# A change to a kernel

A Trainium2 kernel in raw Bass. Each change is traced through the code before it is run; then its result is given, and at the end why.

## The inputs

From the reference program:

~~~python
D_MODEL = 1024
BATCH = 1
SEQ = 128
DEPTH = 2
DEC_BATCH = 1
DEC_SEQ = 512
PAST_LEN = 128
GRID_W = 64
N_EVEN = (DEPTH + 1) // 2
N_ODD = DEPTH // 2
EPS = 1e-6
Q_BLOCK = 128
ROPE_BASE = 10000.0
B_HEADS = 8
B_KV_HEADS = 2
B_HEAD_DIM = 64
A_HEADS = 4
A_QK_DIM = 64
A_V_DIM = 128
A_CHUNK = 64
EVEN_IN = B_HEADS * B_HEAD_DIM + 2 * B_KV_HEADS * B_HEAD_DIM + A_HEADS * (2 * A_QK_DIM + 2 * A_V_DIM) + 4 * A_HEADS
EVEN_MIX = B_HEADS * B_HEAD_DIM + A_HEADS * A_V_DIM
C_HEADS = 8
C_Q_LORA = 384
C_KV_LORA = 256
C_NOPE = 64
C_ROPE = 32
C_V = 64
D_RNN = 512
RG_BLOCKS = 8
RG_BW = D_RNN // RG_BLOCKS
RG_C = 8.0
CONV_W = 4
CONV_LEFT = 2
ODD_IN = C_Q_LORA + C_KV_LORA + C_ROPE + 2 * D_RNN
ODD_MIX = C_HEADS * C_V + D_RNN
N_EXPERTS = 16
EXPERT_FF = 512
EC_CAPACITY = 2
kernel_name = 'hybrid_diffusion_prefix_step'
~~~

The reference program's inputs, by name, type and shape:

~~~text
x_prompt: float32 [1, 128, 1024]
x_sample: float32 [1, 512, 1024]
state_mlstm_C: float32 [1, 1, 2, 4, 64, 128]
state_mlstm_n: float32 [1, 1, 2, 4, 64]
state_mlstm_m: float32 [1, 1, 2, 4]
cache_gqa_k: float32 [1, 1, 128, 2, 64]
cache_gqa_v: float32 [1, 1, 128, 2, 64]
cache_mla_ckv: float32 [1, 1, 128, 256]
cache_mla_krope: float32 [1, 1, 128, 32]
state_rglru_h: float32 [1, 1, 2, 512]
c: float32 [1, 1024]
c_ctx: float32 [1024]
norm1_w: float32 [2, 1024]
norm2_w: float32 [2, 1024]
final_norm_w: float32 [1024]
ada_w: float32 [2, 1024, 6144]
ada_b: float32 [2, 6144]
ev_w_in: float32 [1, 1024, 2320]
ev_w_out: float32 [1, 1024, 1024]
gqa_q_norm: float32 [1, 64]
gqa_k_norm: float32 [1, 64]
mlstm_gate_b: float32 [1, 16]
mlstm_norm_w: float32 [1, 512]
od_w_in: float32 [1, 1024, 1696]
od_w_out: float32 [1, 1024, 1024]
mla_q_norm: float32 [1, 384]
mla_kv_norm: float32 [1, 256]
mla_w_uq: float32 [1, 384, 768]
mla_w_ukv: float32 [1, 256, 1024]
rg_conv_w: float32 [1, 4, 512]
rg_conv_b: float32 [1, 512]
rg_wa: float32 [1, 2, 8, 64, 64]
rg_ba: float32 [1, 2, 512]
rg_wx: float32 [1, 2, 8, 64, 64]
rg_bx: float32 [1, 2, 512]
rg_lambda: float32 [1, 2, 512]
router_w: float32 [2, 1024, 16]
exp_w_gate: float32 [2, 16, 1024, 512]
exp_w_up: float32 [2, 16, 1024, 512]
exp_w_down: float32 [2, 16, 512, 1024]
~~~

## The kernel

This version passes the check below. Parts that the changes do not touch are left out, as marked.

~~~python
import math
from contextlib import ExitStack
import concourse.bass as bass
from concourse import mybir
F32 = mybir.dt.float32
# ... lines 6 to 11 stand in the diff
P = 128
D = 1024
KD = D // P
NS, NP = 512, 128
NT = NS + NP
TILES = NT // P
ST = NS // P
PT = ST
EPS = 1e-6
BH, BKV, BD = 8, 2, 64
AH, AQ, AV = 4, 64, 128
EVEN_IN = BH * BD + 2 * BKV * BD + AH * (2 * AQ + 2 * AV) + 4 * AH
C_QB, C_KB, C_VB = 0, BH * BD, (BH + BKV) * BD
C_QA = C_VB + BKV * BD
C_KA = C_QA + AH * AQ
C_VA = C_KA + AH * AQ
C_OA = C_VA + AH * AV
# ... lines 29 to 34 left out
NE, FF = 16, 512
# ... lines 36 to 38 left out
class Steps:
    def __init__(self, eng, sem):
        self.eng, self.sem, self.n = eng, sem, 0
    def __call__(self, ins):
        self.n += 1
        ins.then_inc(self.sem, 1)
        return self.n
    def wait(self):
        self.eng.wait_ge(self.sem, self.n)
    def link(self, ins):
        self(ins)
        self.wait()
# ... lines 51 to 65 left out
def build(nc, A, O):
    ctx = ExitStack()
    with ctx:
        place = {}
# ... lines 70 to 76 left out
        def sem(name):
            in_use.append(nc.alloc_semaphore(name))
            return in_use[-1]
# ... lines 80 to 83 left out
        def dram(name, shape):
            return nc.dram_tensor(name, shape, F32, kind="Internal").ap()
# ... lines 86 to 89 left out
        xT = sb("xT", [P, KD, NT])
        xr = sb("xr", [P, TILES, D])
        proj = sb("proj", [P, TILES, EVEN_IN])
        ident = sb("ident", [P, P])
        small = sb("small", [P, 640])
        hold = sb("hold", [P, 2, D])
        psum = ctx.enter_context(nc.psum_tensor("psum", [P, 8, 512], F32))
        def bank(n, w=512):
            return psum[:, n, 0:w]
        holdf = hold[:, :, :].rearrange("p a b -> p (a b)")
        ringf = ring[:, :, :].rearrange("p a b -> p (a b)")
        projf = proj[:, :, :].rearrange("p a b -> p (a b)")
        ring_r, xT_r, xr_r = rounded("ring", 6 * 4096), rounded("xT", KD * NT), rounded("xr", TILES * D)
# ... lines 103 to 154 left out
                def _(pe):
                    pe.wait_ge(s["consts"], 16 * 3)
                    pe.transpose(bank(0)[:, 0:2 * KD], c_rows[0:2 * KD, :], ident[0:2 * KD, 0:2 * KD]).then_inc(s["cT"], 1)
                    pe.wait_ge(s["silu"], 1)
                    for k in range(KD):
                        pe.wait_ge(s_in[k], 16)
                        mm = piece_product(pe, 0, k, bufs[k], (6, 7))
                    mm.then_inc(s["done"], 1)
                @block.scalar
                def _(act):
                    act.wait_ge(s["cT"], 1)
                    act.activation(cT, bank(0)[:, 0:2 * KD], ACT.Silu).then_inc(s["silu"], 1)
                @block.vector
                def _(dve):
                    own = Steps(dve, s["own"])
                    dve.wait_ge(s["bias"], 16 * GRP)
                    dve.wait_ge(s["done"], 1)
                    chunk_rows(dve, own, 0, (6, 7))
                    dve.sem_inc(s["rows"], 1)
        def project(l, x_in, weights, w_in, units, pieces, late):
# ... lines 175 to 179 left out
            else:
                place = [ring[:, 1, i * D:(i + 1) * D] for i in range(4)] + [ring[:, 2, 0:D]]
            shift, scale, nw = place[0:4:2], place[1:4:2], place[4]
            junk = psum[:, 6:8, :].rearrange("p a n -> p (a n)")
            ssq = small[:, 0:TILES]
# ... lines 185 to 196 left out
            with nc.Block(f"project_{l}") as block:
# ... lines 198 to 240 left out
                def _(pe):
                    for what, n in plan:
# ... lines 243 to 250 left out
                        elif what == "unit":
                            st, mv, w, _, wi, need = units[n]
# ... lines 253 to 266 left out
                def _(act):
                    def root(t):
# ... lines 269 to 287 left out
                def _(dve):
                    own = Steps(dve, s["own"])
# ... lines 290 to 304 left out
                    for what, n in plan:
# ... lines 306 to 310 left out
                        elif what == "piece" and n % KD == KD - 1:
# ... lines 312 to 314 left out
                            dve.wait_ge(s[f"bias{c % 2}"], 16 * GRP * (m // 2 + 1))
                            chunk_rows(dve, mown, c, (6, 7))
                            dve.sem_inc(s["rows"], 1)
                @block.gpsimd
                def _(pool):
                    pool.wait_ge(s["mods"], 16 * 3)
                    for t in range(TILES):
                        if t == ST:
                            pool.wait_ge(s["mods_ctx"], 16 * 2)
                        pool.wait_ge(s["scaled"], t + 1)
                        pool.tensor_tensor(xm[:, t % 2, :], xm[:, t % 2, :], shift[t // ST], ALU.add).then_inc(s["xm"], 1)
                    late(pool, s["late"])
# ... lines 327 to 332 left out
        sc = Carve(ringf, 2 * 4096)
        qT = sc(BKV, BH // BKV, NT)
        kT = sc(NT + P)
        vctx = sc(BKV * BD)
        ML_AT = sc.at
        mqT, mkT = sc(2, NT), sc(2, NT)
        vaug = sc(TILES, AH, AV + 1)
        cols = sc(4, 2, TILES, AH)
        dec = sc(2, 2, TILES)
        carry = sc(2, 2, AV + 1)
        carryp = sc(2, 2, AV + 1)
        masks = sc(2, P)
        sel = sc(AH, P)
# ... lines 346 to 351 stand in the diff
                                             "rot", "qk", "kcache", "out", "m_t", "m_c", "q_t", "q_c", "rows", "c_t", "ex", "exd")}
            cs = Carve(xT[:, :, :].rearrange("p k n -> p (k n)"))
            sq = cs(TILES, 640)
            rotb = Carve(ringf, ROT_AT)(ST, 640)
            gb = small[:, 192:208]
            ssq, rs = small[:, 0:50], small[:, 64:114]
            L = cs(2, NT)[0:4]
            tabs, wqk = cs(ST, 2, BD), cs(2, BD)
            Bc = holdf[0:4, 0:2 * NT].rearrange("p (d n) -> p d n", d=2)
            hc = Carve(ringf, 0)
            a_, M, W1, EN = (hc(2, NT)[0:4] for _ in range(4))
            G = Carve(ringf, 4 * NT)(4, NT)[0:4]
# ... lines 364 to 374 left out
            with nc.Block("prepare_even") as block:
                @block.sync
                def _(sp):
                    st = A["state_mlstm_C"][0, 0]
# ... lines 379 to 424 left out
                def _(dve):
                    own = Steps(dve, s["own"])
# ... lines 427 to 471 left out
                    for step in range(ST + 1):
                        for d in range(2):
                            t = PT if step == ST else ORDER[d][step]
                            lo, hi = t * P, (t + 1) * P
                            if d == 0:
                                src, dst, end = a_[:, 0, lo:hi], M[:, 0, lo:hi], hi - 1
                            else:
                                stop = lo - 1 if lo else None
                                src, dst, end = a_[:, 1, hi - 1:stop:-1], M[:, 1, hi - 1:stop:-1], lo
# ... lines 481 to 495 left out
                    dve.sem_inc(s["ex"], 1)
# ... lines 497 to 500 left out
                    dve.sem_inc(s["ex"], 1)
# ... lines 502 to 505 left out
                def _(act):
# ... lines 507 to 510 left out
                    act.sem_inc(s["sq"], 1)
# ... lines 512 to 518 left out
                    for n in range(2 * TILES):
                        act.wait_ge(s["m_t"], n + 1)
                        dst = (mqT, mkT)[n % 2]
# ... lines 522 to 537 left out
                def _(pe):
# ... lines 539 to 556 left out
                    pe.transpose(bank(6, P), rotb[:, 0, 0:P], ident[:, :]).then_inc(s["m_t"], 1)
                    pe.wait_ge(s["own"], 6)
                    for t in range(TILES):
# ... lines 560 to 562 left out
                        for j in range(4):
                            pe.transpose(bank(2 * (t % 2))[:, j * P:(j + 1) * P],
                                         proj[:, t, j * P:(j + 1) * P], ident[:, :])
                        pe.transpose(bank(2 * (t % 2) + 1, P), proj[:, t, 512:640], ident[:, :]).then_inc(s["q_t"], 1)
                    pe.wait_ge(s["ex"], 2)
                    pe.wait_ge(s["m_c"], 2 * TILES + 1)
                    for kind, src in enumerate((a_, W1, EN, WK)):
                        for d in range(2):
                            for t in range(TILES):
                                at = ((kind * 2 + d) * TILES + t) * AH
                                pe.transpose(bank(6)[:, at:at + 4], src[:, d, t * P:(t + 1) * P], ident[0:4, 0:4])
                    for j in range(2):
                        mm = pe.matmul(bank(7)[:, 10 * j:10 * j + 10], selpair[0:4, j, :], decr.rearrange("p d t -> p (d t)"), start=True, stop=True)
# ... lines 576 to 725 stand in the diff
                            with nc.allow_non_contiguous_dma(reason="words"):
                                sp.dma_start(O[3][0, 0, d, r::2].rearrange("j (d e) -> d j e", e=1), carryp[r * 64:r * 64 + 64, d, :, AV:AV + 1]).then_inc(s["h"], 16)
                        with nc.allow_non_contiguous_dma(reason="words"):
                            sp.dma_start(O[4][0, 0, d].rearrange("(h e) -> h e", e=1), mn[:, d, PT:PT + 1]).then_inc(s["h"], 16)
                    sp.wait_ge(s["h"], 16 * 10)
        def attention(name, heads, scale, q_of, k_of, v_of, slots, tmp, extra=None):
            s = {n: sem(f"{name}_{n}") for n in ("s", "max", "p", "sum", "n", "na", "t", "c0", "c1", "o", "out", "own")}
            extra = extra or {}
            NB = 4
            Pb = tmp(NB, NT)
            mx, nb, rsum, rr = (small[:, 300 + 8 * i:300 + 8 * i + NB] for i in range(4))
            units = [(h, t) for h in range(heads) for t in range(TILES)]
# ... lines 738 to 742 left out
            def scores(u):
                b = 2 * (u % 2)
                return psum[:, b:b + 2, 0:HALF] if wide[u] else psum[:, b, 0:P]
# ... lines 746 to 755 left out
            with nc.Block(name) as block:
                @block.sync
                def _(sp):
                    if "sync" in extra:
                        extra["sync"](sp)
                @block.tensor
                def _(pe):
                    def turn(u):
                        h, t = units[u]
                        wait_rows(pe, u)
                        if u >= 1:
                            pe.wait_ge(s["c0"], u)
                            pe.wait_ge(s["c1"], u)
                        for j in range(TILES if wide[u] else 1):
                            mm = pe.transpose(psum[:, 4 + j // 4, (j % 4) * P:(j % 4 + 1) * P], Pb[:, u % NB, j * P:(j + 1) * P], ident[:, :])
                        mm.then_inc(s["t"], 1)
# ... lines 772 to 808 left out
                    own = Steps(dve, s["own"])
# ... lines 810 to 842 left out
                def _(act):
                    if "scalar" in extra:
                        extra["scalar"](act)
                    for i in range(N + NB - 1):
# ... lines 847 to 852 left out
                        if 1 <= i <= N and by_act(i - 1):
                            u = i - 1
                            act.wait_ge(s["sum"], u + 1)
                            act.activation(Pb[:, u % NB, :], Pb[:, u % NB, :], ACT.Copy, scale=rr[:, u % NB:u % NB + 1]).then_inc(s["na"], 1)
                        if i >= NB - 1:
# ... lines 858 to 860 left out
                            if wide[u]:
                                if t == 0 and h >= NSL:
                                    act.wait_ge(s["o"], (h - NSL) // 2 + 1)
                                act.activation(slots[h % NSL][:, 4, t * P:(t + 1) * P], psum[:, 5, 0:P], ACT.Copy).then_inc(s["c1"], 1)
                            else:
                                act.sem_inc(s["c1"], 1)
                @block.gpsimd
                def _(pool):
                    if "gpsimd" in extra:
                        extra["gpsimd"](pool)
                    for u in range(N):
                        if by_act(u):
                            continue
# ... lines 874 to 921 stand in the diff
        def out_loads(l, w_out, s):
            def issue(sp):
                sp.dma_start(wv, w_out.rearrange("(k p) n -> p k n", p=P)).then_inc(s["w"], 16)
                for cond in range(2):
                    sp.dma_start(hold[:, cond, :], mod_rows[l, cond:cond + 1, 2 * D:3 * D].to_broadcast([P, D])).then_inc(s["gm"], 16)
            return issue
        def out_and_route(l, early, after):
            s = {n: sem(f"o{l}_{n}") for n in ("mods", "mm", "gx", "x", "sq", "root", "own", "xm", "turned", "copied",
                                              "lg", "mx", "ex", "aff", "affT", "top", "it", "st", "row0", "row1")}
            cs = Carve(projf)
            mods, nw = cs(2, 2, D), cs(D)
            junk = cs(D)
# ... lines 934 to 939 left out
            ssq, rstd, mxs, sums = small[:, 0:5], small[:, 8:13], small[:, 16:21], small[:, 24:29]
# ... lines 941 to 943 left out
            with nc.Block(f"out_{l}") as block:
                @block.sync
                def _(sp):
                    for cond in range(2):
                        for j in range(2):
                            sp.dma_start(mods[:, cond, j, :], mod_rows[l, cond:cond + 1, (3 + j) * D:(4 + j) * D].to_broadcast([P, D])).then_inc(s["mods"], 16)
                    sp.dma_start(nw, A["norm2_w"][l:l + 1, :].to_broadcast([P, D])).then_inc(s["mods"], 16)
                    with nc.allow_non_contiguous_dma(reason="64-byte rows"):
                        sp.dma_start(rw, A["router_w"][l].rearrange("(k p) e -> p k e", p=P)).then_inc(s["mods"], 16)
# ... lines 953 to 962 left out
                def _(pe):
# ... lines 964 to 970 left out
                    def turn(t):
                        pe.wait_ge(s["xm"], t + 1)
                        for h in range(2):
                            if t >= 1:
                                pe.wait_ge(s["copied"], 2 * (t - 1) + h + 1)
                            for k in range(4):
                                mm = pe.transpose(bank(4 + h)[:, k * P:(k + 1) * P], xm[:, t % 2, (4 * h + k) * P:(4 * h + k + 1) * P], ident[:, :])
                            mm.then_inc(s["turned"], 1)
                    def logits(t):
                        pe.wait_ge(s["copied"], 2 * t + 2)
                        dst = lg[0][:, t * NE:(t + 1) * NE] if t < ST else lg[1]
# ... lines 982 to 1012 left out
                    own = Steps(dve, s["own"])
# ... lines 1014 to 1082 left out
                def _(act):
                    def root(t):
# ... lines 1085 to 1094 left out
                    def exponent(c):
                        act.wait_ge(s["mx"], c + 1)
                        act.activation(soft[:, trunk[c]], soft[:, trunk[c]], ACT.Exp).then_inc(s["ex"], 1)
# ... lines 1098 to 1190 left out
                    def turn(e, q, n, first):
                        pe.wait_ge(s[f"gat{q}"], 16 * n)
                        if not first:
                            pe.wait_ge(s["xL"], 2 * e)
                        for h in range(2):
                            for k in range(4):
                                mm = pe.transpose(bank(h)[:, k * CAP:(k + 1) * CAP], xg[0:CAP, q, 4 * h + k::KD], ident[0:CAP, 0:CAP])
                            mm.then_inc(s["xT"], 1)
# ... lines 1199 to 1352 left out
        ODD_CUTS = [(0, 512), (512, ODD_TOK - 512), (ODD_TOK, 512), (ODD_TOK + 512, 512)]
# ... lines 1354 to 1418 left out
                    own = Steps(act, s["sq"])
# ... lines 1420 to 1443 left out
                    own = Steps(dve, s["own"])
# ... lines 1445 to 1483 left out
                def _(pool):
                    pool.wait_ge(s["krc"], TILES + 1)
                    for h in range(1, CH):
                        pool.tensor_copy(kT2[64:96, h, :], kT2[64:96, 0, :]).then_inc(s["krd"], 1)
# ... lines 1488 to 1536 left out
        def recurrence(prefetch):
# ... lines 1538 to 1542 left out
            R, I = cs(2, 4, CW), cs(2, 4, CW)
# ... lines 1544 to 1558 left out
            units = [(d, kind, f) for d in range(2) for kind in range(2) for f in range(4)]
            with nc.Block("recurrence") as block:
# ... lines 1561 to 1587 left out
                def _(act):
# ... lines 1589 to 1593 left out
                    for u, (d, kind, f) in enumerate(units):
                        act.wait_ge(s["mm"], u + 1)
                        b = 2 * (u % 4)
                        dst = (R, I)[kind]
                        bias = prmcol(("rg_ba", "rg_bx")[kind], 4 * d + f)
# ... lines 1599 to 1604 left out
                    for d in range(2):
                        for f in range(4):
                            sc = sp_[:, 4 * d + f:4 * d + f + 1]
# ... lines 1608 to 1614 left out
                def _(pool):
                    pool.memset(R[:, :, :, NS:CP], 0.0).then_inc(s["pool"], 1)
                    pool.memset(I[:, :, :, NS:CP], 0.0).then_inc(s["pool"], 1)
                    pool.wait_ge(s["pool"], 2)
                    for n in range(8):
                        d, f = n // 4, n % 4
                        pool.wait_ge(s["sg"], 8 * d + 4 + f + 1)
                        pool.tensor_tensor(I[:, d, f, :], I[:, d, f, :], xc[:, f, :], ALU.mult).then_inc(s["y"], 1)
                @block.vector
                def _(dve):
                    own = Steps(dve, s["own"])
# ... lines 1626 to 1670 left out
        def final_norm():
# ... lines 1672 to 1675 left out
            ssq, rstd = small[:, 0:TILES], small[:, 8:8 + TILES]
            with nc.Block("final_norm") as block:
                @block.sync
                def _(sp):
                    for t in range(TILES):
                        sp.dma_start(xr[:, t, :], x_rows[t * P:(t + 1) * P, :]).then_inc(s_x[t], 16)
                    sp.dma_start(nw, A["final_norm_w"].rearrange("(a n) -> a n", a=1).to_broadcast([P, D])).then_inc(s["w"], 16)
                    for t in range(TILES):
                        sp.wait_ge(s["y"], t + 1)
                        dst = O[1][0, t * P:(t + 1) * P, :] if t < ST else O[0][0]
                        sp.dma_start(dst, xr[:, t, :]).then_inc(s["out"], 16)
                    sp.wait_ge(s["out"], 16 * TILES)
                @block.scalar
                def _(act):
                    for t in range(TILES):
                        act.wait_ge(s_x[t], 16)
                        act.activation(junk, xr[:, t, :], ACT.Square, accum_out=ssq[:, t:t + 1]).then_inc(s["sq"], 1)
                        act.wait_ge(s["sq"], t + 1)
                    act.activation(rstd, ssq, ACT.Sqrt, scale=1.0 / D, bias=EPS).then_inc(s["root"], 1)
                @block.vector
                def _(dve):
                    own = Steps(dve, s["own"])
                    dve.wait_ge(s["root"], 1)
                    own.link(dve.reciprocal(rstd, rstd))
                    dve.wait_ge(s["w"], 16)
                    for t in range(TILES):
                        dve.scalar_tensor_tensor(out=xr[:, t, :], in0=xr[:, t, :], scalar=rstd[:, t:t + 1], in1=nw, op0=ALU.mult, op1=ALU.mult).then_inc(s["y"], 1)
        x_in = [sem(f"x_in{t}") for t in range(TILES)]
        start()
        project(0, x_in, even_w, [sem(f"w_in{i}") for i in range(len(even_w))],
                token_units(W_IN_CUTS, even_w, lambda t, c, n: proj[:, t, c:c + n]),
# ... lines 1707 to 1713 stand in the diff
        def even_values(h, t, j):
            g = h // 4
            if t < ST and j == 0:
                return vctx[:, g * 64:g * 64 + 64]
            return proj[:, (j - 1) if t < ST else PT, C_VB + g * 64:C_VB + g * 64 + 64]
        early = {n: sem("e0_" + n) for n in ("w", "gm")}
        tmp = Carve(ringf, ML_AT)
        slots = [proj[:, :, 0:512], proj[:, :, C_QA:C_QA + 512], tmp(TILES, NS), tmp(TILES, NS)]
        attention("gqa", BH, BD ** -0.5, lambda h, t: qT[:, h // 4, h % 4, t * P:(t + 1) * P],
                  even_keys, even_values, slots, tmp, extra={"sync": out_loads(0, A["ev_w_out"][0], early)})
        ready = expert_semaphores(0)
        out_and_route(0, early, lambda sp: [load_expert(sp, 0, 0, 0, n, ready) for n in range(3)])
        experts(0, ready)
        clear_semaphores()
        x_in = [sem(f"x1_in{t}") for t in range(TILES)]
        project(1, x_in, odd_w, [sem(f"w_odd{i}") for i in range(len(odd_w))], odd_units(), [], odd_zeros)
# ... lines 1730 to 1736 left out
        early = {n: sem("e1_" + n) for n in ("w", "gm")}
        recurrence(out_loads(1, A["od_w_out"][0], early))
        ready = expert_semaphores(1)
# ... lines 1740 to 1742 left out
def tables():
# ... lines 1744 to 1756 left out
    masks = np.stack([np.where(s_ <= t_, 0.0, -1e30), np.where(s_ >= t_, 0.0, -1e30)], axis=1).astype(np.float32)
    sel = np.zeros((4, 4, P), np.float32)
    selpair = np.zeros((4, 2, P), np.float32)
    for h in range(4):
        sel[h, h] = 1
# ... lines 1762 to 1767 left out
def kernel(**inputs):
# ... lines 1769 to 1772 left out
    arrays, A = {}, {}
    for name, a in [*inputs.items(), *tables().items()]:
        a = np.ascontiguousarray(a)
        arrays[f"in_{name}_dram"] = a
        A[name] = nc.dram_tensor(f"in_{name}_dram", a.shape, mybir.dt.from_np(a.dtype), kind="ExternalInput").ap()
    O = [nc.dram_tensor(f"out_{i}_dram", shape, F32, kind="ExternalOutput").ap() for i, shape in enumerate(OUTS)]
# ... lines 1779 to 1781 left out
~~~

## The check

Each version is built for the chip and then run in the instruction-level simulator with its race detector on. The run must end, and the outputs must be finite and agree with the reference within bounds. A version can fail by a data race, a semaphore race, a deadlock, NaN or inf, wrong values, a read of memory that it has not written, or a refusal by the build. The simulator fills memory that was never written with NaN and refuses most reads of bytes that still belong to an earlier tile. The race detector takes semaphore waits and drains, with what follows from them, as order. Queue order serves between TensorE's matmuls and transposes, except in the row-tile case below; on another engine it does not order a compute instruction's write after an earlier compute instruction's read, whatever the distance. It also counts as data races, when nothing orders them, two engines on one PSUM bank and 32-partition quadrant, reads included; two matmuls from different row tiles of one tiling mode into one bank and quadrant; and two Pool instructions in which different Q7 cores both read or both write the same 16 partitions, the cores being counted from each operand's start partition. A wait on an engine's compute instruction covers its earlier compute instructions. Most reads of SBUF or PSUM bytes last written under another tensor's name are refused, padding included.

## Change 1, to the kernel above

~~~diff
--- before.py
+++ after.py
@@ -6,6 +6,7 @@
 F32R = mybir.dt.float32r
 U32 = mybir.dt.uint32
 I32 = mybir.dt.int32
+BF16 = mybir.dt.bfloat16
 ALU = mybir.AluOpType
 ACT = mybir.ActivationFunctionType
 AX = mybir.AxisListType
@@ -346,6 +347,7 @@
         selpair = sc(2, P)
         ROT_AT = sc.at
         negM = sc(2, TILES, P)
+        num_w = sc(512)
         EVEN_TOP = sc.at
         def prepare_even():
             s = {n: sem("ep_" + n) for n in ("in", "own", "act", "pool", "gates", "gT", "sq", "ssq", "rs", "squares",
@@ -576,150 +578,268 @@
                     mm.then_inc(s["c_t"], 1)
             return mn
         def mlstm(mn):
-            s = {n: sem("ml_" + n) for n in ("st", "eb", "E", "W", "mix", "inter", "num", "own", "kw", "upd", "carry", "out", "h")}
-            s2 = Carve(holdf)
-            E = s2(2, 4, P)
-            KW = s2(AH, AQ)
-            its = s2(2, 2, AV + 1)
-            num = Carve(ringf, EVEN_TOP)(2, 2, AV + 1)
-            dn = small[:, 0:4]
-            dn2 = small[:, 4:8]
-            units = []
-            for i in range(ST):
-                units += [(0, i), (1, ST - 1 - i)]
-            units += [(0, PT), (1, PT)]
-            first = {}
-            for u, (d, t) in enumerate(units):
-                first.setdefault(t, u)
+            s = {n: sem("ml_" + n) for n in ("w", "zero", "sel", "nhigh", "nlow", "bits", "kw", "upd", "carry", "qw", "qt", "qc", "sig", "ow",
+                                             "mask", "E", "st", "W", "inter", "out", "own", "dn", "fwd", "both", "sq", "ssq", "root",
+                                             "ready", "turned", "copied", "h")}
+            s2 = Carve(ringf)
+            E = s2(2, 2, 4, P)
+            CS = s2(2, ST - 1, 2, AV + 1)
+            KW = s2(4, AH, AQ)
+            QW = s2(2, AH * AQ)
+            mq1 = s2(2, 2, NS)
+            sq = s2(512)
+            w = num_w
+            identb = nc.alloc_sbuf_tensor_at("ml_ident", [P, P], BF16, offset=place["hold"])
+            maskb = nc.alloc_sbuf_tensor_at("ml_masks", [P, 2, P], BF16, offset=place["hold"] + 2 * P)
+            NR = xT_r[0:36, 0:2 * NT].rearrange("p (d t n) -> p d t n", d=2, t=TILES)
+            selr = xT_r[0:36, 2 * NT:2 * NT + AH * P].rearrange("p (h n) -> p h n", h=AH)
+            dn = small[:, 0:8]
+            ssq, rs = small[:, 32:52], small[:, 64:84]
             HA = proj[:, :, C_VA:C_VA + AH * AV]
+            OA = proj[:, :, C_OA:C_OA + AH * AV]
+            def turn_of(d, i):
+                return i if d == 0 else ST - 1 - i
+            steps = [(d, i) for i in range(ST) for d in range(2)]
+            sums = steps[:-2] + [(0, ST), (1, ST)]
+            def tile_of(d, i):
+                return PT if i == ST else turn_of(d, i)
+            def state(d, i):
+                return carry[:, d] if i == 0 else CS[:, d, i - 1]
             def col(kind, d, t, h):
                 return cols[:, kind, d, t, h:h + 1]
+            order = [PT, 0, 1, 2, 3]
+            CARRIED = len(steps) - 2
             with nc.Block("mlstm") as block:
+                @block.gpsimd
+                def _(pool):
+                    pool.memset(NR.bitcast(F32), 0.0).then_inc(s["zero"], 1)
+                    pool.memset(selr.bitcast(F32), 0.0).then_inc(s["zero"], 1)
+                    pool.tensor_copy(identb[:, :], ident[:, :]).then_inc(s["bits"], 1)
+                    pool.tensor_copy(maskb[:, :, :], masks).then_inc(s["bits"], 1)
+                    for n, (d, i) in enumerate(steps):
+                        t = turn_of(d, i)
+                        if n >= 2:
+                            pool.wait_ge(s["qt"], n - 1)
+                        pool.tensor_tensor(QW[:, n % 2, :].rearrange("p (h d) -> p h d", d=AQ), proj[:, t, C_QA:C_QA + AH * AQ].rearrange("p (h d) -> p h d", d=AQ),
+                                           cols[:, 1, d, t, :].unsqueeze(2).to_broadcast([P, AH, AQ]), ALU.mult).then_inc(s["qw"], 1)
+                    pool.wait_ge(s["w"], 16)
+                    pool.wait_ge(s["sig"], 1)
+                    for t in range(TILES):
+                        pool.tensor_tensor(OA[:, t], OA[:, t], w, ALU.mult).then_inc(s["ow"], 1)
                 @block.tensor
                 def _(pe):
-                    n_inter = 0
-                    for u, (d, t) in enumerate(units):
-                        tok = slice(t * P, (t + 1) * P)
-                        if u >= 1:
-                            pe.wait_ge(s["W"], u)
+                    def add_sum(u):
+                        d, i = sums[u]
+                        t = tile_of(d, i)
+                        pe.wait_ge(s["kw"], u + 1)
+                        if u >= 4:
+                            pe.wait_ge(s["carry"], u - 3)
+                        for j in range(2):
+                            for r in range(2):
+                                mm = pe.matmul(psum[r * 64:r * 64 + 64, 4 + u % 4, j * 129:(j + 1) * 129], KW[:, u % 4, 2 * j + r, :],
+                                               vaug[:, t, 2 * j + r, :], start=True, stop=True)
+                        mm.then_inc(s["upd"], 1)
+                    def turn_query(n):
+                        pe.wait_ge(s["qw"], n + 1)
+                        if n >= 2:
+                            pe.wait_ge(s["qc"], n - 1)
+                        for j in range(2):
+                            mm = pe.transpose(bank(2 + n % 2)[:, j * P:(j + 1) * P], QW[:, n % 2, j * P:(j + 1) * P], ident[:, :])
+                        mm.then_inc(s["qt"], 1)
+                    def bounds(i, d):
+                        t = order[i]
+                        if i:
+                            pe.wait_ge(s["E"], 2 * (i - 1) + d + 1)
+                        pe.matmul(bank(2 + d).rearrange("p (i n) -> p i n", i=4), identb[:, :], maskb[:, d, :].unsqueeze(1).to_broadcast([P, 4, P]),
+                                  start=True, stop=False, skip_group_check=True)
+                        for n in range(4):
+                            r, j = n // 2, n % 2
+                            mm = pe.matmul(psum[:, 2 + d, n * P:(n + 1) * P], selr[:, 2 * j + r, :], NR[:, d, t, :],
+                                           start=False, stop=(n == 3), skip_group_check=True)
+                        mm.then_inc(s["mask"], 1)
+                    def scores(i):
+                        tok = slice(order[i] * P, (order[i] + 1) * P)
+                        if i:
+                            pe.wait_ge(s["W"], 2 * i)
                         for j in range(2):
                             for r in range(2):
                                 mm = pe.matmul(psum[:, r, j * P:(j + 1) * P], mkT[r * 64:r * 64 + 64, j, tok],
                                                mqT[r * 64:r * 64 + 64, j, tok], start=True, stop=True)
                         mm.then_inc(s["st"], 1)
-                        if u >= 1:
-                            pe.wait_ge(s["E"], u)
-                        for i in range(4):
-                            r, j = i // 2, i % 2
-                            pe.matmul(psum[:, 2, i * P:(i + 1) * P], ident[:, :], masks[:, d, :], start=(i == 0), stop=False, skip_group_check=True)
-                        for i in range(4):
-                            r, j = i // 2, i % 2
-                            mm = pe.matmul(psum[:, 2, i * P:(i + 1) * P], sel[0:4, 2 * j + r, :], negM[0:4, d, t, :],
-                                           start=False, stop=(i == 3), skip_group_check=True)
-                        mm.then_inc(s["eb"], 1)
-                        if t != PT:
-                            if u >= 2:
-                                pe.wait_ge(s["carry"], u - 1)
-                            if u >= 1:
-                                pe.wait_ge(s["inter"], n_inter)
-                            for j in range(2):
-                                for r in range(2):
-                                    mm = pe.matmul(psum[:, 5 + r, j * 129:(j + 1) * 129], mqT[r * 64:r * 64 + 64, j, tok],
-                                                   carry[r * 64:r * 64 + 64, d, j, :], start=True, stop=True)
-                            n_inter += 1
-                            mm.then_inc(s["mix"], 1)
-                        pe.wait_ge(s["kw"], u + 1)
-                        if u >= 1:
-                            pe.wait_ge(s["carry"], u)
+                    def from_state(i, d):
+                        t = order[i]
                         for j in range(2):
                             for r in range(2):
-                                mm = pe.matmul(psum[r * 64:r * 64 + 64, 7, j * 129:(j + 1) * 129], KW[:, 2 * j + r, :],
-                                               vaug[:, t, 2 * j + r, :], start=True, stop=True)
-                        mm.then_inc(s["upd"], 1)
-                        pe.wait_ge(s["W"], u + 1)
-                        if u >= 1:
-                            pe.wait_ge(s["num"], u)
+                                pe.matmul(psum[:, 4 + 2 * d + r, j * 129:(j + 1) * 129], mq1[r * 64:r * 64 + 64, d, j, t * P:(t + 1) * P],
+                                          state(d, turn_of(d, t))[r * 64:r * 64 + 64, j, :], start=(j == 0), stop=False, skip_group_check=True)
+                    def from_tile(i, d):
+                        t = order[i]
+                        pe.wait_ge(s["W"], 2 * i + d + 1)
                         for j in range(2):
                             for r in range(2):
-                                mm = pe.matmul(psum[:, 3 + r, j * 129:(j + 1) * 129], E[:, u % 2, 2 * r + j, :],
-                                               vaug[:, t, 2 * j + r, :], start=True, stop=True)
+                                mm = pe.matmul(psum[:, 4 + 2 * d + r, j * 129:(j + 1) * 129], E[:, i % 2, d, 2 * r + j, :],
+                                               vaug[:, t, 2 * j + r, :], start=(t == PT and j == 0), stop=(j == 1), skip_group_check=True)
                         mm.then_inc(s["out"], 1)
+                    def turn(n):
+                        pe.wait_ge(s["ready"], n + 1)
+                        if n >= 4:
+                            pe.wait_ge(s["copied"], n - 3)
+                        for k in range(4):
+                            mm = pe.transpose(bank(n % 4)[:, k * P:(k + 1) * P], HA[:, n, k * P:(k + 1) * P], ident[:, :])
+                        mm.then_inc(s["turned"], 1)
+                    for u in range(len(sums)):
+                        add_sum(u)
+                        turn_query(u)
+                    pe.wait_ge(s["bits"], 2)
+                    pe.wait_ge(s["nlow"], 1)
+                    pe.wait_ge(s["sel"], 2)
+                    pe.wait_ge(s["qc"], len(steps))
+                    for i, t in enumerate(order):
+                        bounds(i, 0)
+                        bounds(i, 1)
+                        scores(i)
+                        if i == 0:
+                            pe.wait_ge(s["carry"], len(sums))
+                        else:
+                            pe.wait_ge(s["fwd"], i)
+                            pe.wait_ge(s["both"], i)
+                        for d in range(2):
+                            if t != PT:
+                                from_state(i, d)
+                        from_tile(i, 0)
+                        from_tile(i, 1)
+                    for n in range(TILES):
+                        turn(n)
                 @block.scalar
                 def _(act):
-                    n_inter = 0
-                    for u, (d, t) in enumerate(units):
-                        act.wait_ge(s["eb"], u + 1)
-                        if u >= 2:
-                            act.wait_ge(s["out"], u - 1)
-                        for i in range(4):
-                            r, j = i // 2, i % 2
-                            mm = act.activation(E[:, u % 2, i, :], psum[:, 2, i * P:(i + 1) * P], ACT.Exp, bias=col(0, d, t, 2 * j + r))
-                        mm.then_inc(s["E"], 1)
-                        if t != PT:
-                            n_inter += 1
-                            act.wait_ge(s["mix"], n_inter)
-                            if u >= 1:
-                                act.wait_ge(s["num"], u)
-                            for r in range(2):
-                                for j in range(2):
-                                    mm = act.activation(its[:, r, j, :], psum[:, 5 + r, j * 129:(j + 1) * 129], ACT.Copy,
-                                                        scale=col(1, d, t, 2 * j + r))
-                            mm.then_inc(s["inter"], 1)
+                    def exponent(i, d):
+                        t = order[i]
+                        act.wait_ge(s["mask"], 2 * i + d + 1)
+                        if i >= 2:
+                            act.wait_ge(s["out"], 2 * (i - 2) + d + 1)
+                        for n in range(4):
+                            r, j = n // 2, n % 2
+                            ex = act.activation(E[:, i % 2, d, n, :], psum[:, 2 + d, n * P:(n + 1) * P], ACT.Exp, bias=col(0, d, t, 2 * j + r))
+                        ex.then_inc(s["E"], 1)
+                    def forward(i):
+                        act.wait_ge(s["dn"], i + 1)
+                        for n in range(4):
+                            r, j = n // 2, n % 2
+                            h = 2 * j + r
+                            cp = act.activation(HA[:, order[i], h * AV:(h + 1) * AV], psum[:, 4 + r, j * 129:j * 129 + AV], ACT.Copy, scale=dn[:, n:n + 1])
+                        cp.then_inc(s["fwd"], 1)
+                    def squares(i):
+                        act.wait_ge(s["both"], i + 1)
+                        if i:
+                            act.wait_ge(s["ssq"], i)
+                        act.activation(sq, HA[:, order[i]], ACT.Square).then_inc(s["sq"], 1)
+                    act.activation(OA, OA, ACT.Sigmoid).then_inc(s["sig"], 1)
+                    act.wait_ge(s["zero"], 1)
+                    act.activation(NR[0:4], negM[0:4], ACT.Copy).then_inc(s["nhigh"], 1)
+                    for n, (d, i) in enumerate(steps):
+                        t = turn_of(d, i)
+                        act.wait_ge(s["qt"], n + 1)
+                        act.activation(mq1[:, d, :, t * P:(t + 1) * P], bank(2 + n % 2, 256).rearrange("p (j c) -> p j c", j=2), ACT.Copy).then_inc(s["qc"], 1)
+                    for i in range(TILES):
+                        exponent(i, 0)
+                        if i:
+                            forward(i - 1)
+                        exponent(i, 1)
+                        if i:
+                            squares(i - 1)
+                    forward(TILES - 1)
+                    squares(TILES - 1)
+                    act.wait_ge(s["ssq"], TILES)
+                    act.activation(rs, ssq, ACT.Sqrt, scale=1.0 / AV, bias=EPS).then_inc(s["root"], 1)
+                    for n in range(TILES):
+                        act.wait_ge(s["turned"], n + 1)
+                        act.activation(xT[:, 4:8, n * P:(n + 1) * P], bank(n % 4).rearrange("p (k c) -> p k c", k=4), ACT.Copy).then_inc(s["copied"], 1)
                 @block.vector
                 def _(dve):
                     own = Steps(dve, s["own"])
-                    n_inter = 0
-                    for u, (d, t) in enumerate(units):
-                        if u >= 1:
-                            dve.wait_ge(s["upd"], u)
-                        dve.tensor_tensor(KW, proj[:, t, C_KA:C_KA + AH * AQ].rearrange("p (h d) -> p h d", d=AQ),
+                    def weigh_keys(u):
+                        d, i = sums[u]
+                        t = tile_of(d, i)
+                        if u >= 4:
+                            dve.wait_ge(s["upd"], u - 3)
+                        dve.tensor_tensor(KW[:, u % 4], proj[:, t, C_KA:C_KA + AH * AQ].rearrange("p (h d) -> p h d", d=AQ),
                                           cols[:, 3, d, t, :].unsqueeze(2).to_broadcast([P, AH, AQ]), ALU.mult).then_inc(s["kw"], 1)
-                        dve.wait_ge(s["st"], u + 1)
-                        dve.wait_ge(s["E"], u + 1)
-                        dve.tensor_tensor(E[:, u % 2].rearrange("p (r j) n -> p r (j n)", r=2), E[:, u % 2].rearrange("p (r j) n -> p r (j n)", r=2),
-                                          psum[:, 0:2, 0:2 * P], ALU.mult).then_inc(s["W"], 1)
+                    def next_state(u):
+                        d, i = sums[u]
                         dve.wait_ge(s["upd"], u + 1)
-                        if t == PT:
-                            dve.tensor_copy(carryp[:, d].rearrange("p j e -> p (j e)"), bank(7, 258)).then_inc(s["carry"], 1)
-                        else:
-                            dve.wait_ge(s["mix"], n_inter + 1)
-                            for j in range(2):
-                                ins = dve.scalar_tensor_tensor(out=carry[:, d, j, :], in0=carry[:, d, j, :], scalar=dec[:, j, d, t:t + 1],
-                                                               in1=bank(7)[:, j * 129:(j + 1) * 129], op0=ALU.mult, op1=ALU.add)
-                                if j == 0:
-                                    own(ins)
-                            ins.then_inc(s["carry"], 1)
-                        dve.wait_ge(s["out"], u + 1)
-                        o = psum[:, 3:5, 0:258]
-                        nv = num.rearrange("p r j e -> p r (j e)")
-                        if t == PT:
-                            own.link(dve.tensor_copy(nv, o))
-                        else:
-                            n_inter += 1
-                            dve.wait_ge(s["inter"], n_inter)
-                            own.link(dve.tensor_tensor(nv, its.rearrange("p r j e -> p r (j e)"), o, ALU.add))
-                        dve.sem_inc(s["num"], 1)
-                        d4 = num[:, :, :, AV]
-                        dn4 = dn.rearrange("p (r j) -> p r j", r=2)
-                        dn24 = dn2.rearrange("p (r j) -> p r j", r=2)
-                        own.link(dve.tensor_scalar(dn4, d4, -1.0, None, ALU.mult))
-                        own.link(dve.tensor_tensor(dn4, dn4, d4, ALU.max))
-                        own.link(dve.tensor_tensor(dn24, dn4, cols[:, 2, d, t, :].rearrange("p (j r) -> p r j", r=2), ALU.max))
-                        own.link(dve.reciprocal(dn, dn2))
-                        for i in range(4):
-                            r, j = i // 2, i % 2
+                        if i == ST:
+                            dve.tensor_copy(carryp[:, d].rearrange("p j e -> p (j e)"), bank(4 + u % 4, 258)).then_inc(s["carry"], 1)
+                            return
+                        if u >= 2:
+                            dve.wait_ge(s["carry"], u - 1)
+                        for j in range(2):
+                            ins = dve.scalar_tensor_tensor(out=state(d, i + 1)[:, j, :], in0=state(d, i)[:, j, :], scalar=dec[:, j, d, tile_of(d, i):tile_of(d, i) + 1],
+                                                           in1=bank(4 + u % 4)[:, j * 129:(j + 1) * 129], op0=ALU.mult, op1=ALU.add)
+                            if j == 0:
+                                own(ins)
+                        ins.then_inc(s["carry"], 1)
+                    def weights(i, d):
+                        dve.wait_ge(s["st"], i + 1)
+                        dve.wait_ge(s["E"], 2 * i + d + 1)
+                        e4 = E[:, i % 2, d].rearrange("p (r j) n -> p r (j n)", r=2)
+                        dve.tensor_tensor(e4, e4, psum[:, 0:2, 0:2 * P], ALU.mult).then_inc(s["W"], 1)
+                    def normalise(i):
+                        t = order[i]
+                        dve.wait_ge(s["out"], 2 * i + 2)
+                        if i:
+                            dve.wait_ge(s["fwd"], i)
+                        d8 = psum[:, 4:8, 0:258].rearrange("p b (j e) -> p b j e", e=129)[:, :, :, AV]
+                        d4 = d8.rearrange("p (d r) j -> p d r j", d=2)
+                        dn4 = dn.rearrange("p (d r j) -> p d r j", d=2, r=2)
+                        for d in range(2):
+                            neg = dve.scalar_tensor_tensor(out=dn4[:, d], in0=d4[:, d], scalar=-1.0, in1=cols[:, 2, d, t, :].rearrange("p (j r) -> p r j", r=2),
+                                                           op0=ALU.mult, op1=ALU.max)
+                        own.link(neg)
+                        own.link(dve.tensor_tensor(dn.rearrange("p (b j) -> p b j", j=2), dn.rearrange("p (b j) -> p b j", j=2), d8, ALU.max))
+                        dve.reciprocal(dn, dn).then_inc(s["dn"], 1)
+                        dve.wait_ge(s["fwd"], i + 1)
+                        for n in range(4):
+                            r, j = n // 2, n % 2
                             h = 2 * j + r
                             dst = HA[:, t, h * AV:(h + 1) * AV]
-                            if first[t] == u:
-                                ins = dve.tensor_scalar(dst, num[:, r, j, 0:AV], dn[:, i:i + 1], None, ALU.mult)
-                            else:
-                                ins = dve.scalar_tensor_tensor(out=dst, in0=num[:, r, j, 0:AV], scalar=dn[:, i:i + 1], in1=dst,
-                                                               op0=ALU.mult, op1=ALU.add)
-                            own(ins)
-                        dve.wait_ge(s["own"], own.n)
+                            ins = dve.scalar_tensor_tensor(out=dst, in0=psum[:, 6 + r, j * 129:j * 129 + AV], scalar=dn[:, 4 + n:5 + n], in1=dst,
+                                                           op0=ALU.mult, op1=ALU.add)
+                        ins.then_inc(s["both"], 1)
+                    def reduce(i):
+                        t = order[i]
+                        dve.wait_ge(s["sq"], i + 1)
+                        dve.tensor_reduce(ssq[:, 4 * t:4 * t + 4], sq.rearrange("p (h d) -> p h d", d=AV), AX.X, ALU.add).then_inc(s["ssq"], 1)
+                    for u in range(4):
+                        weigh_keys(u)
+                    dve.wait_ge(s["zero"], 2)
+                    dve.tensor_copy(selr[0:4], sel[0:4]).then_inc(s["sel"], 1)
+                    dve.tensor_copy(selr[32:36], sel[0:4]).then_inc(s["sel"], 1)
+                    dve.wait_ge(s["nhigh"], 1)
+                    dve.tensor_tensor(NR[32:36], negM[0:4], NR[0:4], ALU.subtract).then_inc(s["nlow"], 1)
+                    for u in range(len(sums)):
+                        next_state(u)
+                        if u + 4 < len(sums):
+                            weigh_keys(u + 4)
+                    for i in range(TILES):
+                        weights(i, 0)
+                        weights(i, 1)
+                        if i:
+                            reduce(i - 1)
+                        normalise(i)
+                    reduce(TILES - 1)
+                    dve.wait_ge(s["root"], 1)
+                    own.link(dve.reciprocal(rs, rs))
+                    for t in range(TILES):
+                        dve.wait_ge(s["ow"], t + 1)
+                        for h in range(AH):
+                            sl = slice(h * AV, (h + 1) * AV)
+                            ins = dve.scalar_tensor_tensor(out=HA[:, t, sl], in0=HA[:, t, sl], scalar=rs[:, 4 * t + h:4 * t + h + 1], in1=OA[:, t, sl],
+                                                           op0=ALU.mult, op1=ALU.mult)
+                        ins.then_inc(s["ready"], 1)
                 @block.sync
                 def _(sp):
-                    sp.wait_ge(s["carry"], len(units))
+                    sp.dma_start(w, A["mlstm_norm_w"].to_broadcast([P, 512])).then_inc(s["w"], 16)
+                    sp.wait_ge(s["carry"], len(sums))
                     for d in range(2):
                         for r in range(2):
                             sp.dma_start(O[2][0, 0, d, r::2].rearrange("j d e -> d j e"), carryp[r * 64:r * 64 + 64, d, :, 0:AV]).then_inc(s["h"], 16)
@@ -874,48 +994,6 @@
                         pool.wait_ge(s["sum"], u + 1)
                         w = NT if wide[u] else P
                         pool.tensor_scalar(Pb[:, u % NB, 0:w], Pb[:, u % NB, 0:w], rr[:, u % NB:u % NB + 1], None, ALU.mult).then_inc(s["n"], 1)
-        def mix_even():
-            s = {n: sem("mx_" + n) for n in ("w", "sq", "ssq", "root", "sig", "own", "ready", "turned", "copied")}
-            HA = proj[:, :, C_VA:C_VA + 512]
-            w = Carve(ringf, EVEN_TOP)(512)
-            sq = Carve(ringf, ML_AT)(TILES, 512)
-            ssq, rs = small[:, 0:20], small[:, 32:52]
-            with nc.Block("mix_even") as block:
-                @block.sync
-                def _(sp):
-                    sp.dma_start(w, A["mlstm_norm_w"].to_broadcast([P, 512])).then_inc(s["w"], 16)
-                @block.scalar
-                def _(act):
-                    act.activation(sq, HA, ACT.Square).then_inc(s["sq"], 1)
-                    act.activation(proj[:, :, C_OA:C_OA + 512], proj[:, :, C_OA:C_OA + 512], ACT.Sigmoid).then_inc(s["sig"], 1)
-                    act.wait_ge(s["ssq"], 1)
-                    act.activation(rs, ssq, ACT.Sqrt, scale=1.0 / AV, bias=EPS).then_inc(s["root"], 1)
-                    for t in range(TILES):
-                        act.wait_ge(s["turned"], t + 1)
-                        act.activation(xT[:, 4:8, t * P:(t + 1) * P], bank(t % 4).rearrange("p (k c) -> p k c", k=4), ACT.Copy).then_inc(s["copied"], 1)
-                @block.vector
-                def _(dve):
-                    own = Steps(dve, s["own"])
-                    dve.wait_ge(s["sq"], 1)
-                    dve.tensor_reduce(ssq.rearrange("p (t h) -> p t h", t=TILES), sq.rearrange("p t (h d) -> p t h d", d=AV), AX.X, ALU.add).then_inc(s["ssq"], 1)
-                    dve.wait_ge(s["root"], 1)
-                    own.link(dve.reciprocal(rs, rs))
-                    dve.wait_ge(s["w"], 16)
-                    dve.wait_ge(s["sig"], 1)
-                    for t in range(TILES):
-                        h3 = HA[:, t].rearrange("p (h d) -> p h d", d=AV)
-                        own.link(dve.tensor_tensor(h3, h3, rs[:, 4 * t:4 * t + 4].unsqueeze(2).to_broadcast([P, AH, AV]), ALU.mult))
-                        own.link(dve.tensor_tensor(HA[:, t], HA[:, t], w, ALU.mult))
-                        dve.tensor_tensor(HA[:, t], HA[:, t], proj[:, t, C_OA:C_OA + 512], ALU.mult).then_inc(s["ready"], 1)
-                @block.tensor
-                def _(pe):
-                    for t in range(TILES):
-                        pe.wait_ge(s["ready"], t + 1)
-                        if t >= 4:
-                            pe.wait_ge(s["copied"], t - 3)
-                        for k in range(4):
-                            mm = pe.transpose(bank(t % 4)[:, k * P:(k + 1) * P], HA[:, t, k * P:(k + 1) * P], ident[:, :])
-                        mm.then_inc(s["turned"], 1)
         idx = sb("idx", [CAP, NE], I32)
         gate = sb("gate", [CAP, NE])
         wv = ringf[:, 0:2 * 4096].rearrange("p (k n) -> p k n", k=KD)
@@ -1707,7 +1785,6 @@
                 [(c, k) for c in range(1, len(CHUNKS)) for k in range(KD)], lambda pool, done: None)
         mn = prepare_even()
         mlstm(mn)
-        mix_even()
         clear_semaphores()
         def even_keys(h, t):
             return kT[:, 0:NT] if t < ST else kT[:, NT:NT + P]
~~~

### Trace

1. Hunks in order.
- Constants: adds `BF16`.
- Even layout: adds `num_w = sc(512)` between `negM` and `EVEN_TOP`.
- `mlstm`: scratch moves from `hold` to `ringf` offset 0. New are `CS`, `QW`, `mq1`, bf16 `identb`/`maskb` on `hold`'s bytes, `NR`/`selr` in `xT_r`, and 31 semaphores. Banks are 0-1 scores, 2-3 query turns then bounds, 4-7 sums then outputs, 0-3 final turns.
- `mix_even` and its call are removed; its norm, gate and turn move into `mlstm`.

2. Space. `s2` takes E 2048, CS 1548, KW 1024, QW 512, mq1 2048 and sq 512, total 7692 words. `sc` starts at 8192, so nothing persistent is hit. From 8192: qT 5120, kT 768, vctx 128 give `ML_AT` 14208. Then mqT and mkT 2560, vaug 2580, cols 160, dec 20, carry and carryp 1032, masks 256, sel 512, selpair 256 give 21584. negM ends at 22864 and num_w at 23376, below 24576. `rotb` overlaps num_w, but belongs to the earlier block, and num_w is filled by the DMA in `mlstm`.

3. Aliases. `identb` is 256 bytes at `place["hold"]`; `maskb` is 512 bytes from +256. Both are written by Pool under their own names and read by PE after `pe.wait_ge(s["bits"], 2)`. `NR` and `selr` are written and read through `xT_r`, in words 0-1791. The final `xT[:, 4:8, ...]` starts at word 2560, so it is disjoint. Is `mn` overwritten before sync reads it? Its allocation is in left-out lines. The old `s2` used 1796 words of `hold`, so the low part of `hold` is not in question, but `xT` and low `ringf` cannot be excluded from print.

4. Split bounds. Pool zeroes 36 rows. ACT waits `zero` 1 and writes `NR[0:4]`; DVE waits `nhigh` and writes `negM[0:4] - NR[0:4]` to rows 32-35. Both inputs start in quadrant 0. DVE waits `zero` 2 before both `selr` copies. Rows 4-31 are zero in both operands. PE waits `nlow` 1 and `sel` 2. High plus low restores the bound, and rounded 0/1 selectors are exact. The bf16 mask value near -1e30 is still finite and vanishes under Exp.

5. Sums. `steps` has 8 entries; `sums` is six of them plus `(0,4)`, `(1,4)`, also 8. Thus `for u in range(len(sums))` turns all eight queries. At u=0, kw 1 opens bank 4. At u=4, `carry` 1 says bank 4 was read, and `kw` 5 follows `upd` 1 for KW slot 0. At u=7, `carry` 4 frees bank 7. States: i=0..2 write CS 0..2. Same-engine state reads are covered by `dve.wait_ge(s["carry"], u - 1)`, with u=2 waiting for 1. Both `r` products have K=128, with outputs in separate partition halves.

6. Queries. Pool n=2 waits `qt` 1 before rewriting QW slot 0; PE n=2 waits `qc` 1 before bank 2; n=7 waits 6 on each. A 128-column turn gives partition r*64+e, head 2j+r, the layout of `mqT`. Is a query scale in the left-out `mqT` copy lost when raw `C_QA` is used? Lines 522 to 537 are left out, so this cannot be decided.

7. Start-up cycle? DVE issues four key products and waits on Pool's memset and ACT's `nhigh`. ACT needs only Sigmoid and `zero` 1. Pool gives both `zero` increments before any `qt` wait. No cycle closes.

8. Accumulation. For token tiles, `from_state` starts each bank at j=0. As the Trainium skill's PSUM page states, that clears the bank's bits, so j=1 with start off overwrites its disjoint columns; `from_tile` then adds to both. For PT the start is in `from_tile`, j=0. The mask product covers all 512 columns before the four selector products add. r=0 and r=1 state products go to different banks, so distinct row tiles do not meet. Scores also separate r by bank.

9. Bank reuse. At i=0, `carry` 8 frees banks 4-7 and `qc` 8 frees 2-3. At i=1, bounds wait `E` 1 and 2, scores `W` 2, outputs `fwd` 1 and `both` 1. At i=4 those are 7 and 8, 8, 4 and 4. `dn` is signalled after all denominator reads; ACT reads 4-5, and DVE enters 6-7 only after `fwd`. In the tail, `ready` follows all E and W uses; turn 4 waits `copied` 1.

10. Main loop by hand. i=0: masks 1,2 allow E 1,2; scores allow W 1,2; outputs reach 2; DVE issues dn 1. ACT next runs `exponent(1, 0)`, whose mask 3 needs only E 1 and PE past output 2, so it reaches `forward(0)`. `fwd` 1 releases `both` 1. ACT then reaches E 4 and `squares(0)`; DVE gets W 4, then sq 1. Middle i=2: mask 5 follows W 4, and E slot 0 waits `out` 1 and 2. Last i=4: E slot 0 waits `out` 5,6; then forward(4), squares(4), reduce(4) and root run. No cycle.

11. DVE rewriting `dn`: are its own scalar reads from the previous pass ordered? `normalise(i)` waits `fwd` i, which does not cover the last four products. But `reduce(i - 1)` comes first and waits `sq` i, and ACT gave that after `both` i. The reads are ordered. `sq` reuse waits `ssq` i, and E rewriting waits `out`.

12. Values. `d8` is [P,4,2] in order d,r,j, as `dn` is. max(-d, bound), then max with d, gives max(|d|, bound). Each instruction has one PSUM tensor input. Forward uses dn 0-3, backward 4-7, head 2j+r. The first denominator pair is completed by the wait on `neg`, which covers its predecessor.

13. Gate. Pool waits `w` 16 and `sig` 1, multiplies OA by w, and DVE waits `ow` t+1. The final product is HA*rs*OA, the old result with factors reordered. The root follows all five reductions, ordering earlier HA reads before rewriting. Pool operands all start at partition 0, so cores keep their partitions.

14. Removed waits leave with `mix_even` and with the old `mlstm` body. Sync still makes ten output increments on `h`, with `w` apart. Semaphores rise from 22 to 31 for this part; the full total is not printed. `inter` is never waited on.

15. The riskiest visible access is the `dn` rewrite, closed by `dve.wait_ge(s["sq"], i + 1)` in `reduce`. Remaining exposure is unseen: `mn`'s place and the query scale. No printed line yields a fault, so a pass is forecast.

Verdict before the run: it passes the check (chance of passing: 77 in 100).

### Result

The version passed the check. It also gave the right result on a Trainium2 chip.

## Why change 1 passed

A near version was refused by the build:

~~~text
AssertionError: memset: ap has dtype dt.float32r, which MEMSET cannot write (the compiler back end fails NEFF generation with NCC_IXCG864, an ISA check); memset a float32 bitcast of the access pattern instead, ap.bitcast(dt.float32), which fills it with the constant's float32 bits (a float32r matmul truncates the low 12 mantissa bits of whatever the tile holds)
  line 1851, in kernel: build(nc, A, O)
  line 1782, in build: mlstm(mn)
  line 613, in mlstm: @block.gpsimd
  line 615, in _: pool.memset(NR, 0.0).then_inc(s["zero"], 1)
~~~

From that version to this one:

~~~diff
--- before.py
+++ after.py
@@ -613,6 +613,6 @@
                 @block.gpsimd
                 def _(pool):
-                    pool.memset(NR, 0.0).then_inc(s["zero"], 1)
-                    pool.memset(selr, 0.0).then_inc(s["zero"], 1)
+                    pool.memset(NR.bitcast(F32), 0.0).then_inc(s["zero"], 1)
+                    pool.memset(selr.bitcast(F32), 0.0).then_inc(s["zero"], 1)
                     pool.tensor_copy(identb[:, :], ident[:, :]).then_inc(s["bits"], 1)
                     pool.tensor_copy(maskb[:, :, :], masks).then_inc(s["bits"], 1)
@@ -790,6 +790,11 @@
                             dve.wait_ge(s["fwd"], i)
                         d8 = psum[:, 4:8, 0:258].rearrange("p b (j e) -> p b j e", e=129)[:, :, :, AV]
-                        own.link(dve.tensor_tensor(dn.rearrange("p (b j) -> p b j", j=2), d8,
-                                                   cols[:, 2, :, t, :].rearrange("p d (j r) -> p d r j", r=2), ALU.abs_max))
+                        d4 = d8.rearrange("p (d r) j -> p d r j", d=2)
+                        dn4 = dn.rearrange("p (d r j) -> p d r j", d=2, r=2)
+                        for d in range(2):
+                            neg = dve.scalar_tensor_tensor(out=dn4[:, d], in0=d4[:, d], scalar=-1.0, in1=cols[:, 2, d, t, :].rearrange("p (j r) -> p r j", r=2),
+                                                           op0=ALU.mult, op1=ALU.max)
+                        own.link(neg)
+                        own.link(dve.tensor_tensor(dn.rearrange("p (b j) -> p b j", j=2), dn.rearrange("p (b j) -> p b j", j=2), d8, ALU.max))
                         dve.reciprocal(dn, dn).then_inc(s["dn"], 1)
                         dve.wait_ge(s["fwd"], i + 1)
~~~

The line where the build could most easily stop is `pool.memset(NR.bitcast(F32), 0.0)`, with its twin for `selr`. Both are slices of `xT_r`. The near version wrote `pool.memset(NR, 0.0)`, and the build refused it: MEMSET cannot write an access pattern of dtype float32r. That rule comes from the message. The bitcast keeps the same bytes and fills them with float32 zero bits. The message warns that a float32r matmul truncates low mantissa bits, which cannot alter zero.

The fill is needed. Only rows 0-3 and 32-35 receive values, while the product reads 36 rows, so rows 4-31 must be written in both operands and add nothing to the product; the fill makes them zero in both. The values are ordered after the fill: ACT waits `zero` 1 before `NR[0:4]`, DVE waits `zero` 2 before `selr` and follows `nhigh` before `NR[32:36]`, and PE waits `nlow` 1 and `sel` 2.

The near version also differs in `normalise`, where it used `ALU.abs_max` on `d8` and `cols`. Its build stopped at the memset, so whether that form would have been accepted is not run. The form that passed takes the maximum of -d and the bound, then of that and d, which gives max(|d|, bound).

The trace in hindsight. The forecast was right. Steps 8 to 12 carried it: accumulation starts, bank reuse, the loop by hand and the `dn` rewrite, and their numbers recount. Step 4 was incomplete: "Pool zeroes 36 rows" checks order and coverage but never asks whether MEMSET may write the dtype of `xT_r`, the point on which the near version fell. Step 12 did close the denominator formula. Step 3 left the place of `mn` open and step 6 the query scale, both on left-out lines; the pass shows that neither spoils the result. Step 14 left the total of semaphores open, and the build found enough.

To carry over. When a change adds a memset on a float32r view, check that the access pattern is bitcast to float32, and that the fill is ordered before the partial writes and the product that reads the gap rows.
